# A change to a kernel

A Trainium2 kernel in raw Bass. Each change is traced through the code before it is run; then its result is given, and at the end why.

## The inputs

From the reference program:

~~~python
D_MODEL = 1024
BATCH = 1
SEQ = 256
DEPTH = 2
GRID_W = 64
CTX_LEN = 256
HEAD_DIM = 64
N_HEADS_TOTAL = D_MODEL // HEAD_DIM
A_HEADS = N_HEADS_TOTAL // 2
A_KV_HEADS = A_HEADS // 4
A_REP = A_HEADS // A_KV_HEADS
B_HEADS = N_HEADS_TOTAL // 4
C_HEADS = N_HEADS_TOTAL // 4
DIFF_DIM = HEAD_DIM // 2
WIN_H_MAX = 8
WIN_W = 16
Q_BLOCK = 128
FFN_DIM = ((8 * D_MODEL // 3 + 127) // 128) * 128
ROPE_THETA = 10000.0
EPS = 1e-6
IN_SIZES = (A_HEADS * HEAD_DIM, A_KV_HEADS * HEAD_DIM, A_KV_HEADS * HEAD_DIM,
            B_HEADS * HEAD_DIM, B_HEADS * HEAD_DIM, B_HEADS * HEAD_DIM,
            C_HEADS * HEAD_DIM, C_HEADS * HEAD_DIM, C_HEADS * HEAD_DIM)
IN_COLS = A_HEADS * HEAD_DIM + 2 * A_KV_HEADS * HEAD_DIM + 3 * B_HEADS * HEAD_DIM + 3 * C_HEADS * HEAD_DIM
N_META = 16
BLOCK = 128
N_PAD = BLOCK - N_META
FOX_HEADS = 8
FOX_HEAD_DIM = D_MODEL // 16
FOX_WIDTH = FOX_HEADS * FOX_HEAD_DIM
GLA_HEADS = 4
GLA_WIDTH = D_MODEL // 2
GLA_DK = GLA_DV // 2
def setup_inputs(seed=0):
    out = dict(first_inputs(seed))
    for name, value in second_inputs(seed + 1).items():
        if name != "x":
            out[name + "_2"] = value
    return out
def setup_inputs(seed=0):
    import zlib
    import numpy as np
    out = dict(_drawn_inputs(seed))
    spreads = {}
    factors = {'g_norm1': 8.0,
     'gq_a': 8.0,
     'gk_a': 8.0,
     'gq_b': 8.0,
     'gk_b': 8.0,
     'rpb_b': 8.0,
     'gq_c': 8.0,
     'gk_c': 8.0,
     'lambda_q1': 6.446,
     'lambda_k1': 5.477,
     'lambda_q2': 5.983,
     'lambda_k2': 3.208,
     'g_subln': 22.815,
     'g_norm2': 5.505,
     'conv_b': 5.971,
     'g_gla_out_2': 95.966,
     'g_post_ffn1_2': 24.032,
     'g_pre_ffn2_2': 22.549,
     'g_post_ffn2_2': 45.577,
     'w_alpha_up_2': 4.149,
     'b_alpha_2': 8.0,
     'b_f_2': 64.0,
     'g_pre_ffn1_2': 8.0,
     'g_pre_mix_2': 8.0,
     'g_post_mix_2': 26.657}
    for name, (base, spread) in spreads.items():
        noise = np.random.default_rng([zlib.crc32(name.encode()), seed]).standard_normal(out[name].shape)
        drawn = base * np.exp(spread * noise) if base else spread * noise
        out[name] = __import__('jax').numpy.asarray(drawn.astype(out[name].dtype))
    for name, factor in factors.items():
        out[name] = (out[name] * factor).astype(out[name].dtype)
    return out
~~~

## The kernel

This version passes the check below. Parts that the changes do not touch are left out, as marked.

~~~python
import math
from contextlib import ExitStack
import numpy as np
import concourse.bass as bass
from concourse import mybir
F32 = mybir.dt.float32
F32R = mybir.dt.float32r
I32 = mybir.dt.int32
ALU = mybir.AluOpType
ACT = mybir.ActivationFunctionType
AX = mybir.AxisListType
P = 128
D = 1024
KT = D // P
FT = 22
TX = 256
TC = 256
T1 = TX + TC
NMETA = 16
T2 = NMETA + TX
EPS = 1e-6
NEG = -1e30
RING = 4
CH = KT * P
ADA_RING = 4
AHEAD = 3
GROUP = 3
X0 = T1 - TX
X2 = X0 - NMETA
BANK = 512
# ... lines 31 to 36 stand in the diff
MIX_DENSE, MIX = 41, 49
FIRST_GV, FIRST_FV, FIRST_FQK, FIRST_GR, FIRST_GATE = 5, 9, 13, 21, 25
Z_AT, DIAG_AT, EDGE_AT, LEV_AT, FOX_AT, GLA_AT, SILU_AT = 4, 6, 9, 10, 16, 18, 31
FOX_PER, FOX_END = (3, 2), (12, 20)
_ROWS1 = (("b_ada", 48), ("g_norm1", 8), ("g_norm2", 8), ("conv_w", 132), ("conv_b", 44), ("gq_a", 1), ("gk_a", 1),
          ("gq_b", 1), ("gk_b", 1), ("gq_c", 1), ("gk_c", 1), ("g_subln", 1), ("lambda_q1", 1), ("lambda_k1", 1),
          ("lambda_q2", 1), ("lambda_k2", 1))
# ... lines 44 to 47 left out
    for rows in (_ROWS1, _ROWS2):
        for layer in range(2):
            for name, count in rows:
                at[name, layer] = n
                n += count
    return at, -(-n // P) * P
def mix_order():
# ... lines 55 to 60 stand in the diff
    def over(self, base, d):
        return self.i * (self.unroll // d) + (base + self.k) // d
def steps(eng, n, unroll, peel=0):
    turns = n // unroll
    if turns - peel < 2:
        peel = turns
    for i in range(peel):
        for k in range(unroll):
            yield Step(i, k, unroll)
    if turns > peel:
        with eng.Fori(peel, turns) as i:
            for k in range(unroll):
                yield Step(i, k, unroll)
    for k in range(n - turns * unroll):
        yield Step(turns, k, unroll)
class Stage:
    def __init__(self, name, source, n, tiles, n0, g0):
        self.name, self.source, self.n, self.tiles, self.n0, self.g0 = name, source, n, tiles, n0, g0
# ... lines 79 to 102 left out
def build_program(nc, io):
    stages, n_chunks = plan()
    row, n_rows = vector_rows()
    ctx = ExitStack()
    with ctx:
# ... lines 108 to 117 left out
        base = nc.sbuf_base - slab_bytes if nc.sbuf_base >= slab_bytes else 0
        xT = sb("xT", [P, KT, T1])
        hH = sb("hH", [P, KT, T1], F32R)
        hL = sb("hL", [P, KT, T1], F32R)
# ... lines 122 to 126 left out
        cols = sb("cols", [P, n_rows])
        eps_col = sb("eps_col", [P, 1])
        mod = sb("mod", [P, NADA, 2])
        amod = sb("amod", [P, 2, KT, 2])
# ... lines 131 to 149 left out
        nh32 = sb("nh32", [P, KT, T1])
        top[0] = ffn_top + 4 * 2 * T1
        nsq = sb("nsq", [P, 2, T1])
        nrstd = sb("nrstd", [P, 2, T1])
# ... lines 154 to 169 left out
        ada_raw = nc.alloc_sbuf_tensor_at("ada_raw", [P, ADA_RING, CH], F32, offset=base + top[0])
# ... lines 171 to 179 left out
        ada_rows = sb("ada_rows", [P, 4 * P])
        silu_first = sb("silu_first", [P, KT, 32])
# ... lines 182 to 236 left out
        sp = sb("sp", [P, 3, 2, T2])
# ... lines 238 to 244 left out
        ps = ctx.enter_context(nc.psum_tensor("ps", [P, 8, BANK], F32))
# ... lines 246 to 248 left out
        ada_loaded = [sem(f"ada_loaded{s}") for s in range(ADA_RING)]
# ... lines 250 to 252 left out
        ada_row_ready = sem("ada_row_ready")
        ada_turned = sem("ada_turned")
# ... lines 255 to 276 left out
        mod_ready = sem("mod_ready")
# ... lines 278 to 281 left out
        root_ready = sem("root_ready")
# ... lines 283 to 285 left out
        t_ready = sem("t_ready")
        hh_ready = sem("hh_ready")
        h_ready = sem("h_ready")
# ... lines 289 to 382 left out
        norms = {}
# ... lines 384 to 388 left out
        before = None
# ... lines 390 to 399 left out
        split_before, post_before = {}, {}
# ... lines 401 to 407 left out
        def segments(n):
            if n.T == T1:
                return ((0, TX, 0, X0, X0), (TX, TC, 1, 0, 0))
            return ((0, TX, 0, X0, 0),)
        def xs(k, lo):
            return xT[:, k, X2 + lo:T1]
        class PairStep:
            def __init__(self, l, n, idx, qt, m, ends):
# ... lines 416 to 423 left out
                for c in range(2):
                    r0, n = 64 * c, 64
# ... lines 426 to 433 left out
                    else:
                        keys, tile = [h[:, 5 + p, :] for h in (qkH, qkL)], p
                        self.v.append(384 + 64 * (2 * (p - 6) + c))
                        r0, n = r0 + 32 * m, 32
# ... lines 438 to 475 left out
        def head_chunk(l, i):
            st, j = (S[f"k{l}"], i) if i < 5 else (S[f"q{l}"], i - 5)
            return st, Step(0, j, 8), (st.g0 + j) % 4, head_tiles(l)[i]
        SUMS = {3: (0, 1), 4: (2, 3), **{c: (c - 1,) for c in range(5, 14)}}
        TURNS = {4: (0,), 5: (1, 2, 3), **{c: (c - 2,) for c in range(6, 15)}}
        def ada_hook(h):
            return ADA_FIRST + 2 * h, ADA_FIRST + 2 * h + 1
        def roped_by(l, i):
            return N_ROPE * l + ropes_before[i] + 1
        S = stages
# ... lines 486 to 492 left out
            return bank_free[g % 4], g // 4 + 2
        ADA_GROUPS = NADA // 4
        block = ctx.enter_context(nc.Block())
        @block.sync
        def _(sp):
            sp.dma_start(rows_in[:], io["rows"].rearrange("(g p) c -> p g c", p=P)).then_inc(rows_loaded, 16)
# ... lines 499 to 509 stand in the diff
                down = st.name.startswith("down")
                for s in steps(sp, st.n, 12 if down else RING):
                    if st.n0 == 0 and s.j < EARLY:
                        continue
                    slot = (st.n0 + s.k) % RING
                    sp.wait_ge(l_split, st.n0 + s.j + 1)
                    if down:
                        part = s.k % 3
                        size = DOWN_PARTS[part] * P
                        src = w[bass.ds(s.over(0, 3), 1), :, part * CH:part * CH + size].rearrange("o p c -> (o p) c")
                    else:
                        size = CH
                        src = w[bass.ds(s.j + first, 1)].rearrange("o p c -> (o p) c")
                    sp.dma_start(raw[:, slot, 0:size], src).then_inc(raw_loaded[slot], 16)
            out = io["out"].rearrange("(k p) t -> p k t", p=P)
            for q in range(4):
                sp.wait_ge(last_pair, q + 1)
                sp.dma_start(out[:, 2 * q:2 * q + 2], xT[:, 2 * q:2 * q + 2, X0:T1]).then_inc(out_done, 16)
            sp.wait_ge(out_done, 64)
        @block.gpsimd
        def _(pool):
            pool.dma_start(ident[:], io["ident"]).then_inc(tables_loaded, 16)
            pool.dma_start(xT[:, :, X0:T1], io["xT"].rearrange("(k p) t -> p k t", p=P)).then_inc(x_loaded, 16)
            pool.dma_start(xT[:, :, 0:TC], io["ctxT"].rearrange("(k p) t -> p k t", p=P)).then_inc(x_loaded, 16)
            for l in range(2):
                def attention_tables():
                    pool.dma_start(band[:], io["band"]).then_inc(attn_tables, 16)
                    for qt in range(2):
                        for r in range(2):
                            first = 3 - (2 * qt + r)
                            pool.dma_start(bias_b[64 * r:64 * r + 64, qt].rearrange("p h (k c) -> p h k c", c=64),
                                           io["rpb"][l, :, :, first:first + 4, :]).then_inc(attn_tables, 16)
                if l == 0:
                    pool.wait_ge(ada_used, ADA_FIRST)
                else:
                    pool.wait_ge(h_ready, 8 * (2 * l + 1))
                pool.dma_start(blocks[:], io["blocks"]).then_inc(head_tables, 16)
                pool.dma_start(rope[:], io["rope"]).then_inc(head_tables, 16)
                if l == 0:
                    for j in range(ADA_FIRST, NADA):
                        pool.wait_ge(ada_used, j - 3 if j < ADA_FIRST + 2 else j - 1)
                        pool.dma_start(ada_raw[:, j % 2, :], io["w_ada"][0, j]).then_inc(ada_rest_loaded[j % 2], 16)
# ... lines 552 to 555 left out
                for st in pair_steps(l):
                    pool.wait_ge(pair_inv, st.g + 1)
                    for c in range(2):
                        w = probs[:, st.g % 4, c, 0:st.nk]
                        last = pool.tensor_scalar(w, w, hinv[:, st.g % 4, c:c + 1], lam[:, l, 6:7] if st.m else 1.0, ALU.mult,
                                                  ALU.mult)
                    last.then_inc(pair_scaled, 1)
                if l == 0:
                    for j in range(NADA):
                        pool.wait_ge(ada_used, NADA + j)
                        pool.dma_start(ada_next[:], io["w_ada"][1, j]).then_inc(ada_next_loaded, 16)
            pool.wait_ge(h_ready, 24)
            pool.dma_start(xT[:, :, X2:X0], io["metaT"].rearrange("(k p) t -> p k t", p=P)).then_inc(meta_loaded, 16)
            for l in range(2):
                pool.wait_ge(y_ready, y_tiles[f"down1_{l}"] + 8)
                for dst, name in ((mask[:, T2 - P:T2], "causal"), (lmask[:], "lmask"), (wal[32:48], "wal%d" % l)):
                    src = io["w_alpha"][l].rearrange("r (t c) -> r t c", c=P) if name.startswith("wal") else io[name]
                    pool.dma_start(dst, src).then_inc(mix_tables, 16)
        @block.tensor
        def _(pe):
            def product(out, a_h, a_l, b_h, b_l, start, stop):
                pe.matmul(out, a_h, b_h, start=start, stop=False)
                pe.matmul(out, a_h, b_l, start=False, stop=False)
# ... lines 579 to 590 stand in the diff
                        pe.matmul(ps[:, bank, lo:T], w_h, src[0][:, k, lo:T], start=k == 0, stop=False)
                        pe.matmul(ps[:, bank, lo:T], w_l, src[0][:, k, lo:T], start=False, stop=False)
                    pe.wait_ge(low, base + k + 1)
                    for slot, bank in tiles:
                        last = pe.matmul(ps[:, bank, lo:T], tile_w(slot, k)[0], src[1][:, k, lo:T], start=False, stop=k == KT - 1)
                        if k == KT - 1:
                            last.then_inc(chunk_used, 1)
            def feature_major(st, T, src=(hH, hL), peel=0, after=None, skip=0, mid=None, lo=0):
                for s in steps(pe, st.n, RING, peel=max(peel, skip > 0)):
                    if isinstance(s.j, int) and s.j < skip:
                        continue
                    slot, bank = (st.n0 + s.k) % RING, (st.g0 + s.k) % 4
                    pe.wait_ge(l_split, RING + st.n0 + s.j + 1)
                    pe.wait_ge(bank_free[bank], s.over(st.g0, 4) + 1)
                    for k in range(KT):
                        last = product(ps[:, bank, lo:T], *tile_w(slot, k), src[0][:, k, lo:T], src[1][:, k, lo:T],
# ... lines 607 to 612 left out
            def token_major(st, tiles, hook):
                for i, (j, w) in enumerate(groups(st)):
                    slot, banks = (st.n0 + j) % RING, [(st.g0 + j + i) % 4 for i in range(w)]
# ... lines 616 to 626 left out
            def ada_chunk(bank, t, chunk, pad):
                for k in range(KT):
                    j = 32 * (k % 4)
                    last = pe.matmul(ps[j:j + 32, bank, t * P:(t + 1) * P], pad[:, k, :], chunk[:, k * P:(k + 1) * P],
                                     start=k < 4, stop=k >= 4)
                last.then_inc(ada_used, 1)
            def turn_rows(bank, g, rows):
                for t in range(4):
                    last = pe.matmul(ps[:, bank, bass.ds(g * 8 + 2 * t, 2)], rows[:, t * P:(t + 1) * P], ada_sel[:],
                                     start=True, stop=True)
                last.then_inc(ada_turned, 1)
            def next_ada_first(s):
                if s.j >= 4 + GROUP:
                    return
                if s.j == 4:
                    pe.wait_ge(ada_row_ready, ADA_GROUPS + 1)
# ... lines 643 to 646 left out
            def next_ada(s):
                g = s.i + 1
                if s.k == 0:
                    pe.wait_ge(ada_row_ready, ADA_GROUPS + g)
# ... lines 651 to 654 left out
            def down(st, T, src, p0, lo=0):
                for s in steps(pe, st.n, 12):
                    slot, bank, part = (st.n0 + s.k) % RING, (st.g0 + s.k // 3) % 4, s.k % 3
# ... lines 658 to 667 left out
            def norm(n):
                pe.wait_ge(sq_added, (KT - 2) * (n.idx + 1))
                pe.matmul(ps[:, 5, 0:n.T], ones[:], n.nrstd[:, 0, 0:n.T], start=True, stop=False)
                pe.wait_ge(sq_ready, 8 * n.idx + 8)
                pe.matmul(ps[:, 5, 0:n.T], ones[:], n.nsq[:, 1, 0:n.T], start=False, stop=True).then_inc(ss_ready, 1)
# ... lines 673 to 677 left out
            def pair_attention(l):
# ... lines 679 to 699 left out
                def values(st):
                    pe.wait_ge(even_copied, st.g + 1)
                    pe.wait_ge(odd_copied, st.g + 1)
                    if l == 0 and st.g == 0:
                        pe.wait_ge(mod_ready, 2)
# ... lines 705 to 729 left out
            pe.sem_inc(chunk_used, RING)
# ... lines 731 to 740 left out
            for l in range(2):
                tq = T1 if l == 0 else TX
                n = norms["n1", l]
                if l == 1:
                    norm(n)
                else:
                    pe.wait_ge(silu_c_ready, 1)
                    for j in range(ADA_FIRST):
                        g, slot = j // 4, j % ADA_RING
# ... lines 750 to 763 stand in the diff
                    g = (ADA_FIRST + 2 * h) // 4
                    if h % 2 == 0:
                        pe.wait_ge(ada_row_ready, g)
                        if h:
                            turn_rows(7, g - 1, ada_rows)
                    for j in ada_hook(h):
                        pe.wait_ge(ada_rest_loaded[j % 2], 16 * (h + 1))
                        ada_chunk(6, j % 4, ada_raw[:, j % 2, :], silu_first)
                tiles = head_tiles(l)
                def head_sums(i):
                    _, _, size, _, T = tiles[i]
# ... lines 775 to 786 left out
                    pe.matmul(ps[:, 5, 0:TX], blocks[:, 2, :], qk[:, tiles[i][0], 0:TX], start=True, stop=True).then_inc(rot_ready, 1)
                def in_values(i, t):
                    if i == 0 and t == 3:
                        head_sums(N_HEADT - 1)
                        rest_ada(11)
                        rotated(N_HEADT - 2)
                    if i and t % 2:
# ... lines 794 to 800 stand in the diff
                    slot = (st.n0 + s.j) % RING
                    pe.wait_ge(l_split, RING + st.n0 + s.j + 1)
                    pe.wait_ge(bank_free[bank], (st.g0 + s.j) // 4 + 1)
                    for k in range(KT):
                        last = product(ps[:, bank, 0:T], *tile_w(slot, k), hH[:, k, 0:T], hL[:, k, 0:T], k == 0, k == KT - 1)
                    last.then_inc(chunk_used, 1)
                    head_sums(SUMS[i][0])
# ... lines 808 to 813 left out
                if l == 0:
                    pe.wait_ge(ada_row_ready, ADA_GROUPS)
                    turn_rows(7, ADA_GROUPS - 1, ada_rows)
# ... lines 817 to 832 left out
                if l == 0:
                    pe.wait_ge(ada_row_ready, 2 * ADA_GROUPS)
                    turn_rows(7, ADA_GROUPS - 1, ada_next_rows)
            def mix(l):
                st, n = S[f"mix_{l}"], norms["pre_mix", l]
                def dense(ci):
                    kind, di = ORDER[ci]
                    slot = (st.n0 + ci) % RING
# ... lines 841 to 855 left out
                def out_tiles(kind, j, slot):
                    high, low = (foxHL[:, 0:4], foxHL[:, 4:8]) if kind == "fox" else (glaH[:], glaL[:])
# ... lines 858 to 930 left out
                def cross():
                    pe.wait_ge(xlev_ready, 8 * l + 1)
                    pe.wait_ge(lev_read, 8 * l + 1)
                    for h in range(4):
                        p0, t = (h % 2) * 64, h // 2
                        k0 = edge[p0:p0 + 64, 0, t, 0:NMETA]
# ... lines 937 to 1025 left out
        def _(act):
            links = [0]
            def link(ins):
                links[0] += 1
                ins.then_inc(act_chain, 1)
                act.wait_ge(act_chain, links[0])
            def split(st, s, ahead=AHEAD):
                base = st.n0 + ahead
                if isinstance(s.j, int) and base + s.j >= n_chunks:
                    return
                slot = (base + s.k) % RING
                act.wait_ge(raw_loaded[slot], s.over(base, RING) * 16 + 16)
                act.wait_ge(chunk_used, base + s.j + 1)
                act.activation(wh[:, slot, :], raw[:, slot, :], ACT.Copy).then_inc(h_split, 1)
# ... lines 1040 to 1045 left out
            def modulated(n):
                base = 8 * split_before[n.idx]
                for k in range(KT):
                    act.wait_ge(t_ready, base + k + 1)
                    for t0, tn, c, _, _ in segments(n):
                        ins = act.activation(hH[:, k, t0:t0 + tn], n.nh32[:, k, t0:t0 + tn], ACT.Identity,
                                             bias=mod[:, (24 if n.which else 0) + k, c:c + 1])
# ... lines 1053 to 1070 left out
            def pair_attention(l):
# ... lines 1072 to 1079 left out
                def exps(st):
# ... lines 1081 to 1083 left out
                    for c in range(2):
                        last = act.activation(probs[:, st.g % 4, c, 0:st.nk], ps[:, 2 * (st.g % 2) + c, 0:st.nk], ACT.Exp,
                                              bias=hmax[:, st.g % 2, c:c + 1], accum_out=hsum[:, st.g % 4, c:c + 1])
# ... lines 1087 to 1121 left out
            def silus(st, p0, lo):
# ... lines 1123 to 1126 left out
                for s in steps(act, st.n, RING, peel=1):
# ... lines 1128 to 1130 left out
                    pair = s.over(0, 2)
# ... lines 1132 to 1137 left out
            def values_to_sbuf(st, dst, tiles, after):
                for which, (j, w) in enumerate(groups(st)):
# ... lines 1140 to 1142 left out
                    for i in range(w):
                        bank, t0, tn = (st.g0 + j + i) % 4, i * 2, min(4 // w, tiles - i * 2)
# ... lines 1145 to 1148 left out
            def mix(l):
# ... lines 1150 to 1159 left out
                for ci in range(MIX):
# ... lines 1161 to 1199 left out
                    if 0 <= h < 4 and odd:
# ... lines 1201 to 1203 left out
                        act.activation(grs[:, lo:], ps[:, 7, lo:T2], ACT.Ln, bias=eps_col[:]).then_inc(gla_ln, 1)
                        act.wait_ge(gla_ln, 4 * l + h + 1)
                        act.activation(grs[:, lo:], grs[:, lo:], ACT.Exp, scale=-0.5).then_inc(gla_rs, 1)
                    if ci == Z_AT + 1:
# ... lines 1208 to 1210 left out
                        for t in range(2):
                            ins = act.activation(z2[:, 0, t, :], ps[:, 6 + t, 0:T2], ACT.Identity, bias=col("b_alpha_2", l, t))
                        link(ins)
                        ins = act.activation(z5[0:8, 1, :], z5[0:8, 0, :], ACT.Abs)
                        link(act.activation(z2[:, 1], z2[:, 0], ACT.Abs))
                        act.sem_inc(z_in, 1)
# ... lines 1217 to 1219 left out
                        act.activation(z2[:, 1], z2[:, 2], ACT.Ln, bias=1.0).then_inc(z_ln, 1)
# ... lines 1221 to 1264 left out
            link(act.activation(silu_c[:], cols[:, 0:16].rearrange("p (s k) -> p k s", s=2), ACT.Silu))
            act.activation(silu_first[:, :, 0:2], silu_c[:], ACT.Copy).then_inc(silu_c_ready, 1)
            for l in range(2):
                n = norms["n1", l]
                if l == 0:
                    act.preload_act_table_set("natural_log_exp_and_others")
                    act.wait_ge(lam_sum, 1)
                    act.activation(lam[:, :, 2:4], ps[:, 6, 0:4].rearrange("p (l c) -> p l c", c=2), ACT.Exp).then_inc(lam_exp, 1)
# ... lines 1273 to 1283 stand in the diff
                    g, T = N_HEADT * l + i, tiles[i][4]
                    act.wait_ge(head_ss, g + 1)
                    if i >= 2:
                        act.wait_ge(head_n, g - 1)
                    act.activation(hln[:, i % 2, 0:T], ps[:, 4, 0:T], ACT.Ln, bias=eps_col[:]).then_inc(head_ln, 1)
                    act.wait_ge(head_ln, g + 1)
                    act.activation(hrs[:, i % 2, 0:T], hln[:, i % 2, 0:T], ACT.Exp, scale=-0.5).then_inc(head_rs, 1)
                def head_high(i):
                    t, turned, T = tiles[i][0], tiles[i][3], tiles[i][4]
                    act.wait_ge(head_n, N_HEADT * l + i + 1)
                    if turned is not None:
# ... lines 1295 to 1302 left out
                for i in range(N_HEADT):
                    st, s, bank, (t, _, _, _, T) = head_chunk(l, i)
# ... lines 1305 to 1343 left out
                for s in steps(act, st.n, RING, peel=1):
                    bank, r, part = (st.g0 + s.k) % 4, (s.k // 2) % 2, s.k % 2
                    pair = s.over(0, 2)
                    split(st, s)
                    wait_tile(st, s)
                    if part == 0 and not (isinstance(pair, int) and pair < 2):
                        act.wait_ge(act32_ready, p0 + pair - 1)
                    tap, b = row["conv_w", l] + 44 + FT * part, row["conv_b", l] + FT * part
                    act.activation(conv[:, r, part, 0:tq], ps[:, bank, 0:tq], ACT.Identity,
                                   bias=cols[:, bass.ds(pair + b, 1)],
                                   scale=cols[:, bass.ds(pair + tap, 1)]).then_inc(conv_mid, 1)
                    if part == 1:
                        if not (isinstance(pair, int) and pair == 0):
                            round_act(s.k // 2 + 1, pair - 1)
                        act.wait_ge(conv_done, p0 + pair + 1)
# ... lines 1359 to 1376 left out
            for l in range(2):
                def ffn(which):
# ... lines 1379 to 1383 left out
                    for s in steps(act, st.n, 12, peel=2 * (st.n0 + st.n == n_chunks)):
                        split(st, s)
                        if s.k % 3 == 2:
# ... lines 1387 to 1391 left out
                            act.activation(y2[:, tile, lo:].rearrange("p a t -> p (a t)"), ps[:, bank, lo:T2], ACT.Copy,
                                           scale=gains2[:, l, 2 * which - 2, tile]).then_inc(bank_free[bank], 1)
                    act.drain()
                    act.sem_inc(y_ready, 8)
# ... lines 1396 to 1412 left out
                act.sem_inc(y_ready, 8)
# ... lines 1414 to 1420 left out
        def _(dve):
            links = [0]
            def link(ins):
                links[0] += 1
                ins.then_inc(dve_chain, 1)
                dve.wait_ge(dve_chain, links[0])
            def split(st, s, ahead=AHEAD):
                base = st.n0 + ahead
                if isinstance(s.j, int) and base + s.j >= n_chunks:
                    return
                slot = (base + s.k) % RING
                dve.wait_ge(h_split, base + s.j + 1)
                dve.tensor_tensor(wl[:, slot, :], raw[:, slot, :], wh[:, slot, :].bitcast(F32),
                                  ALU.subtract).then_inc(l_split, 1)
# ... lines 1435 to 1440 left out
            def add_square(n):
# ... lines 1442 to 1447 left out
                ins = dve.tensor_tensor(n.nrstd[:, 0, n.lo:T], n.nsq[:, 0, n.lo:T] if k == 1 else n.nrstd[:, 0, n.lo:T],
                                        n.nsq[:, k % 2 if ring else k, n.lo:T], ALU.add)
                if ring:
                    ins.then_inc(sq_added, 1)
                elif k == KT - 2:
                    ins.then_inc(sum_ready, 1)
                else:
                    link(ins)
            def transition(p, n=None, st=None):
                g0 = 8 * post_before[p.idx]
                dve.wait_ge(root_ready, p.idx + 1)
                def scaled(k):
                    dve.tensor_tensor(p.nh32[:, k, p.lo:], y2[:, k, p.lo:], p.rstd, ALU.mult).then_inc(post_t, 1)
                def added(k):
                    dve.wait_ge(post_t, g0 + k + 1)
                    dve.tensor_tensor(xs(k, p.lo), p.nh32[:, k, p.lo:], xs(k, p.lo), ALU.add).then_inc(x_tile, 1)
# ... lines 1464 to 1473 left out
                dve.sem_inc(x_ready, 1)
                if n:
                    rest(n, KT - 1)
                    split(st, Step(0, 0, RING))
                    for _ in range(KT - 2):
                        add_square(n)
                    split(st, Step(0, 1, RING))
                    dve.wait_ge(root_ready, n.idx + 1)
            def last_norm(p):
                dve.wait_ge(root_ready, p.idx + 1)
                rstd = p.rstd.unsqueeze(1).to_broadcast([P, 2, TX])
                def scaled(q):
                    t = slice(2 * q, 2 * q + 2)
                    dve.tensor_tensor(p.nh32[:, t, p.lo:], y2[:, t, p.lo:], rstd, ALU.mult).then_inc(last_scaled, 1)
                scaled(0)
                for q in range(4):
                    if q < 3:
                        scaled(q + 1)
                    t = slice(2 * q, 2 * q + 2)
                    dve.wait_ge(last_scaled, q + 1)
                    dve.tensor_tensor(xT[:, t, X0:T1], p.nh32[:, t, p.lo:], xT[:, t, X0:T1], ALU.add).then_inc(last_pair, 1)
            def rest(n, k):
# ... lines 1496 to 1522 stand in the diff
                    split(st, s)
                    if per == 3 and s.k % 3 != 2:
                        continue
                    t = s.over(0, 3) if per == 3 else s.j
                    bank = (st.g0 + (s.k // 3 if per == 3 else s.k)) % 4
                    wait_tile(st, s)
                    segs = ((0, TX, 0, X0), (TX, TC, 1, 0)) if T == T1 else ((0, TX, 0, X0),)
                    for t0, tn, c, x0 in segs:
                        x = xT[:, bass.ds(t, 1), x0:x0 + tn].rearrange("p a t -> p (a t)")
                        g = mod[:, bass.ds(t + gate, 1), c:c + 1].rearrange("p a c -> p (a c)")
                        last = dve.scalar_tensor_tensor(x, ps[:, bank, t0:t0 + tn], g, x, ALU.mult, ALU.add)
# ... lines 1534 to 1536 left out
                dve.sem_inc(x_ready, 8)
            def next_ada_rows(g):
                dve.wait_ge(ada_used, g * 4 + (NADA + 4))
                dve.wait_ge(ada_turned, g + ADA_GROUPS)
                dve.tensor_copy(ada_next_rows[:], ps[:, 4, :]).then_inc(ada_row_ready, 1)
            def pair_attention(l):
# ... lines 1543 to 1546 left out
                for i in range(n + 7):
                    if 9 <= i and i - 9 < n and run[i - 9].last and run[i - 9].diff:
                        st = run[i - 9]
                        dve.wait_ge(diff_h, 2 * l + st.idx + 1)
                        dve.tensor_tensor(hL[:, st.p, 0:tq], csum[:, 0:tq], hH[:, st.p, 0:tq].bitcast(F32),
                                          ALU.subtract).then_inc(diff_l, 1)
# ... lines 1553 to 1568 left out
                    if 5 <= i < n + 5 and run[i - 5].last and not run[i - 5].diff:
                        st = run[i - 5]
                        dve.wait_ge(pair_h, 6 * l + st.idx - 1)
                        dve.tensor_tensor(hL[:, st.p, 0:tq], ps[:, st.bank, 0:tq], hH[:, st.p, 0:tq].bitcast(F32),
                                          ALU.subtract).then_inc(pair_l, 1)
                    if 8 <= i and i - 8 < n and run[i - 8].last and run[i - 8].diff:
                        st = run[i - 8]
                        dve.wait_ge(diff_rs, 2 * l + st.idx + 1)
                        dve.scalar_tensor_tensor(csum[:, 0:tq], csum[:, 0:tq], qgain[:, l, 6:7], crs, ALU.mult,
                                                 ALU.mult).then_inc(diff_n, 1)
            def mix(l):
# ... lines 1580 to 1612 left out
                def decayed(lev):
# ... lines 1614 to 1617 left out
                    for c0, n in spans(lev):
                        dlo, dup = halves(dec[:, 0], c0, n, b)
                        xlo, xup = halves(xlev[:, lev % 2], c0, n, b)
                        klo, _ = halves(k, c0, n, b)
                        _, qup = halves(q, c0, n, b)
# ... lines 1623 to 1638 left out
                def edges():
# ... lines 1640 to 1644 left out
                    dve.tensor_tensor(dec[:, 1, :, 0:P], ends[1].to_broadcast([P, 2, P]), cb[:, :, 144:272],
                                      ALU.add).then_inc(dec_in, 1)
# ... lines 1647 to 1683 left out
                def evict(pos):
# ... lines 1685 to 1691 left out
                    src, scale = ps[:, bank, lo:T2], 1.0
# ... lines 1693 to 1708 left out
                    dve.scalar_tensor_tensor(dst, src, scale, rstd_mix[:, lo:], ALU.mult, ALU.mult).then_inc(mix_evicted, 1)
                for ci in range(MIX):
# ... lines 1711 to 1728 left out
                    if 0 <= h < 4 and rest == 0:
                        dve.wait_ge(gla_rs, 4 * l + h + 1)
                        dve.scalar_tensor_tensor(gsb[:, h, late:], osb[:, h % 2, late:], col("g_gla_out_2", l, h), grs[:, late:], ALU.mult,
                                                 ALU.mult).then_inc(gla_n, 1)
# ... lines 1733 to 1768 left out
                    if 0 <= p < 4 and rest == 0:
                        dve.wait_ge(fox_h, 4 * l + p + 1)
                        dve.tensor_tensor(foxHL[:, 4 + p, late:], ps[:, 6, late:T2], foxHL[:, p, late:].bitcast(F32),
                                          ALU.subtract).then_inc(fox_l, 1)
                    if ci == SILU_AT + 1:
                        dve.wait_ge(gr_silu, l + 1)
                        dve.tensor_tensor(gsb[:, :, late:], gsb[:, :, late:], gr[:, :, late:], ALU.mult).then_inc(gla_m, 1)
                    if ci == SILU_AT + 3:
                        dve.wait_ge(gla_h, l + 1)
                        dve.tensor_tensor(glaL[:, :, late:], gsb[:, :, late:], glaH[:, :, late:].bitcast(F32), ALU.subtract).then_inc(gla_l, 1)
# ... lines 1779 to 1788 left out
            dve.sem_inc(consts_set, 1)
            dve.sem_inc(l_split, RING)
            for b in range(4):
                dve.sem_inc(bank_free[b], 1)
# ... lines 1793 to 1799 left out
            dve.sem_inc(cols_ready, 1)
# ... lines 1801 to 1811 left out
            for l in range(2):
                dve.tensor_scalar(lam[:, l, 6:7], lam[:, l, 4:5], 0.6 * math.exp(-0.3 * l) - 0.8, None, ALU.add)
            for l in range(2):
                def modulation(t0, t1, groups):
                    dve.wait_ge(ada_turned, ADA_GROUPS * l + groups)
                    products = ps[:, 7, 2 * t0:2 * t1].rearrange("p (t c) -> p t c", c=2)
                    r = row["b_ada", l]
                    link(dve.tensor_tensor(mod[:, t0:t1], products,
                                           cols[:, r + t0:r + t1].unsqueeze(2).to_broadcast([P, t1 - t0, 2]), ALU.add))
                    for w, name in ((0, "g_norm1"), (1, "g_norm2")):
                        if t0 <= 24 * w + 8 < t1:
                            r = row[name, l]
                            last = dve.scalar_tensor_tensor(amod[:, w], mod[:, 24 * w + 8:24 * w + 16, :], 1.0,
                                                            cols[:, r:r + KT].unsqueeze(2).to_broadcast([P, KT, 2]), ALU.add,
                                                            ALU.mult)
                    link(last)
                    dve.sem_inc(mod_ready, 1)
                def ada_rows_of(g, bank):
                    dve.wait_ge(ada_used, 4 * g + 4)
                    if g:
                        dve.wait_ge(ada_turned, g)
                    dve.tensor_copy(ada_rows[:], ps[:, bank, :]).then_inc(ada_row_ready, 1)
# ... lines 1834 to 1854 stand in the diff
                    dve.wait_ge(head_rs, N_HEADT * l + i + 1)
                    dve.scalar_tensor_tensor(qk[:, t, 0:T], qk[:, t, 0:T], qgain[:, l, gcol:gcol + 1], hrs[:, i % 2, 0:T],
                                             ALU.mult, ALU.mult).then_inc(head_n, 1)
                def head_roped(i):
                    t, which = tiles[i][0], tiles[i][3]
                    if which is None:
                        return
                    b = ropes_before[i] % 2
                    dve.wait_ge(rot_ready, roped_by(l, i))
                    dve.tensor_tensor(rtmp[:, b, 0], qk[:, t, 0:TX], rope[:, 2 * which], ALU.mult)
                    link(dve.tensor_tensor(rtmp[:, b, 1], ps[:, 5, 0:TX], rope[:, 2 * which + 1], ALU.mult))
                    dve.tensor_tensor(qk[:, t, 0:TX], rtmp[:, b, 0], rtmp[:, b, 1], ALU.add).then_inc(roped, 1)
                def head_low(i):
                    t, T = tiles[i][0], tiles[i][4]
                    dve.wait_ge(qk_high, N_HEADT * l + i + 1)
                    dve.tensor_tensor(qkL[:, t, 0:T], qk[:, t, 0:T], qkH[:, t, 0:T].bitcast(F32), ALU.subtract).then_inc(qk_low, 1)
                for i in range(N_HEADT):
                    st, s, _, _ = head_chunk(l, i)
# ... lines 1873 to 1923 left out
                def rest_act(back, j):
                    dve.wait_ge(actH_ready, p0 + j + 1)
                    one = (slice(None), bass.ds(j, 1), slice(0, tq))
                    dve.tensor_tensor(actL[one].rearrange("p a t -> p (a t)"), act32[:, back % 2, 0:tq],
                                      actH[one].rearrange("p a t -> p (a t)").bitcast(F32), ALU.subtract).then_inc(actL_ready, 1)
                for s in steps(dve, st.n, RING, peel=1):
                    bank, r, part = (st.g0 + s.k) % 4, (s.k // 2) % 2, s.k % 2
                    pair = s.over(0, 2)
# ... lines 1932 to 1939 left out
                    dve.scalar_tensor_tensor(y[:, :, 1:TX], v[:, :, 0:TX - 1], cols[:, bass.ds(pair + w0, 1)],
                                             y[:, :, 1:TX], ALU.mult, ALU.add).then_inc(conv_tap, 1)
                    dve.wait_ge(conv_tap, g + 1)
                    ins = dve.scalar_tensor_tensor(y[:, :, 0:TX - 1], v[:, :, 1:TX], cols[:, bass.ds(pair + w0 + 88, 1)],
                                                   y[:, :, 0:TX - 1], ALU.mult, ALU.add)
                    ins.then_inc(bank_free[bank], 1)
                    if part == 1:
                        dve.drain()
                        dve.sem_inc(conv_done, 1)
                        if not (isinstance(pair, int) and pair == 0):
                            rest_act(s.k // 2 + 1, pair - 1)
                        dve.wait_ge(silu_ready, p0 + pair + 1)
                        dve.tensor_tensor(act32[:, r, 0:tq], conv[:, r, 0, 0:tq], conv[:, r, 1, 0:tq],
                                          ALU.mult).then_inc(act32_ready, 1)
# ... lines 1954 to 1965 left out
            dve.wait_ge(root_ready, norms["pre_ffn1", 0].idx + 1)
            for l in range(2):
                def ffn(which):
# ... lines 1969 to 1971 left out
                    def rest_act(back, j):
                        dve.wait_ge(actH_ready, p0 + j + 1)
                        one = (slice(None), bass.ds(j, 1), slice(lo, T2))
                        dve.tensor_tensor(actL2[one].rearrange("p a t -> p (a t)"), act32b[:, back % 2, lo:],
                                          actH2[one].rearrange("p a t -> p (a t)").bitcast(F32),
                                          ALU.subtract).then_inc(actL_ready, 1)
                    for s in steps(dve, st.n, RING, peel=1):
                        if not presplit(st, s, st):
                            split(st, s)
                        pair = s.over(0, 2)
                        bank, r = (st.g0 + s.k) % 4, (s.k // 2) % 2
                        wait_tile(st, s)
                        if s.k % 2 == 0:
                            dve.tensor_tensor(silu2[:, r, lo:], ps[:, bank, lo:T2], rstd,
                                              ALU.mult).then_inc(bank_free[bank], 1)
                            continue
                        if not (isinstance(pair, int) and pair < 2):
                            dve.wait_ge(actL_ready, p0 + pair - 1)
# ... lines 1990 to 2077 left out
    both = lambda w: np.stack([packed(w[l]) for l in range(2)])
# ... lines 2079 to 2094 left out
    for which in (1, 2):
# ... lines 2096 to 2098 left out
def kernel(**inputs):
# ... lines 2100 to 2103 left out
    arrays, io = {}, {}
    for name, a in {**laid_out(given), **constant_tables()}.items():
        a = np.ascontiguousarray(a)
        arrays[f"in_{name}"] = a
        io[name] = nc.dram_tensor(f"in_{name}", a.shape, mybir.dt.from_np(a.dtype), kind="ExternalInput").ap()
    io["out"] = nc.dram_tensor("out_x", (D, TX), F32, kind="ExternalOutput").ap()
# ... lines 2110 to 2112 left out
~~~

## The check

Each version is built for the chip and then run in the instruction-level simulator with its race detector on. The run must end, and the outputs must be finite and agree with the reference within bounds. A version can fail by a data race, a semaphore race, a deadlock, NaN or inf, wrong values, a read of memory that it has not written, or a refusal by the build. The simulator fills memory that was never written with NaN and refuses most reads of bytes that still belong to an earlier tile.

## Change 1, to the kernel above

~~~diff
--- before.py
+++ after.py
@@ -31,6 +31,7 @@
 NADA = 6 * KT
 ADA_FIRST = 2 * KT
 EARLY = 3
+RAW_AT = 6
 DOWN_PARTS = (8, 8, 6)
 TILES2 = ((0, 16), (16, 128), (144, 128))
 GLA_LEVELS = 7
@@ -55,6 +56,8 @@
     tail = [("fox", 0), ("dense", 33), ("fox", 1), ("dense", 34), ("fox", 2), ("dense", 35), ("fox", 3), ("dense", 36),
             ("gla", 0), ("dense", 37), ("gla", 1), ("dense", 38), ("dense", 39), ("gla", 2), ("dense", 40), ("gla", 3)]
     return [("dense", i) for i in range(33)] + tail
+def first_chunk(j):
+    return KT * (j % 2) + j // 2
 class Step:
     def __init__(self, i, k, unroll):
         self.i, self.k, self.unroll, self.j = i, k, unroll, i * unroll + k
@@ -499,11 +502,11 @@
             for j in range(ADA_FIRST):
                 if j >= ADA_RING:
                     sp.wait_ge(ada_used, j - ADA_RING + 1)
-                if j == ADA_FIRST - 4:
+                if j == RAW_AT:
                     for c in range(EARLY):
                         sp.wait_ge(l_split, c + 1)
                         sp.dma_start(raw[:, c, :], io["w_qk"][0, KT + c]).then_inc(raw_loaded[c], 16)
-                sp.dma_start(ada_raw[:, j % ADA_RING, :], io["w_ada"][0, j]).then_inc(ada_loaded[j % ADA_RING], 16)
+                sp.dma_start(ada_raw[:, j % ADA_RING, :], io["w_ada"][0, first_chunk(j)]).then_inc(ada_loaded[j % ADA_RING], 16)
             for st in stages.values():
                 w = io[st.source[0]][st.source[1]]
                 first = st.source[2] if len(st.source) > 2 else 0
@@ -579,12 +582,12 @@
                 return pe.matmul(out, a_l, b_h, start=False, stop=stop)
             def tile_w(slot, t):
                 return wh[:, slot, t * P:(t + 1) * P], wl[:, slot, t * P:(t + 1) * P]
-            def first_group(st, high, low, base, src=(hH, hL), lo=0, T=T2):
+            def first_group(st, high, low, base, src=(hH, hL), lo=0, T=T2, ks=range(KT)):
                 tiles = [((st.n0 + c) % RING, (st.g0 + c) % 4) for c in range(GROUP)]
                 for c, (slot, bank) in enumerate(tiles):
                     pe.wait_ge(l_split, RING + st.n0 + c + 1)
                     pe.wait_ge(bank_free[bank], (st.g0 + c) // 4 + 1)
-                for k in range(KT):
+                for k in ks:
                     pe.wait_ge(high, base + k + 1)
                     for slot, bank in tiles:
                         w_h, w_l = tile_w(slot, k)
@@ -750,14 +753,18 @@
                         if j % 4 == 0 and g >= 2:
                             pe.wait_ge(ada_row_ready, g - 1)
                         pe.wait_ge(ada_loaded[slot], 16 * (j // ADA_RING + 1))
-                        ada_chunk(g % 2, j % 4, ada_raw[:, slot, :], silu_first)
-                        if j == ADA_FIRST - 5:
+                        ada_chunk(3 + g % 2, j % 4, ada_raw[:, slot, :], silu_first)
+                        if j == 2 * 4:
                             norm(n)
                         if j % 4 == 3 and g >= 1:
                             pe.wait_ge(ada_row_ready, g)
                             turn_rows(7, g - 1, ada_rows)
+                        if j == 3 * 4 - 1:
+                            first_group(S["k0"], hh_ready, h_ready, 0, T=T1, ks=range(0, 2))
+                    first_group(S["k0"], hh_ready, h_ready, 0, T=T1, ks=range(2, 4))
                     pe.wait_ge(ada_row_ready, ADA_FIRST // 4)
                     turn_rows(7, ADA_FIRST // 4 - 1, ada_rows)
+                    first_group(S["k0"], hh_ready, h_ready, 0, T=T1, ks=range(4, KT))
                 def rest_ada(h):
                     if l == 1:
                         return
@@ -794,7 +801,8 @@
                         rest_ada(10 + 2 * i + t // 2)
                         if i == 1 and t == 1:
                             rotated(N_HEADT - 1)
-                first_group(S[f"k{l}"], hh_ready, h_ready, 8 * split_before[n.idx], T=T1)
+                if l == 1:
+                    first_group(S["k1"], hh_ready, h_ready, 8 * split_before[n.idx], T=T1)
                 rest_ada(0)
                 for i in range(GROUP, N_HEADT):
                     st, s, bank, (_, _, _, _, T) = head_chunk(l, i)
@@ -1273,11 +1281,12 @@
                     act.wait_ge(x_loaded, 32)
                     for k in range(KT):
                         square(n, k)
+                    for c in range(AHEAD - 1):
+                        split(Stage("", None, 0, 0, 0, 0), Step(0, c, RING), 0)
                 root(n)
                 tq = T1 if l == 0 else TX
                 if l == 0:
-                    for c in range(AHEAD):
-                        split(Stage("", None, 0, 0, 0, 0), Step(0, c, RING), 0)
+                    split(Stage("", None, 0, 0, 0, 0), Step(0, AHEAD - 1, RING), 0)
                 modulated(n)
                 tiles = head_tiles(l)
                 def head_root(i):
@@ -1496,27 +1505,30 @@
                 dve.wait_ge(hh_ready, 8 * split_before[n.idx] + k + 1)
                 dve.scalar_tensor_tensor(hL[:, k, n.lo:T2], xs(k, n.lo), col(n.which, n.layer, k), hH[:, k, n.lo:T2].bitcast(F32), ALU.mult,
                                          ALU.subtract).then_inc(h_ready, 1)
+            def scaled(n, k):
+                for t0, tn, c, x0, r0 in segments(n):
+                    ins = dve.scalar_tensor_tensor(n.nh32[:, k, t0:t0 + tn], xT[:, k, x0:x0 + tn],
+                                                   amod[:, n.which, k, c:c + 1], n.nrstd[:, 1, r0:r0 + tn], ALU.mult,
+                                                   ALU.mult)
+                ins.then_inc(t_ready, 1)
+            def shifted(n, k):
+                base = 8 * split_before[n.idx]
+                dve.wait_ge(t_ready, base + k + 1)
+                dve.wait_ge(hh_ready, base + k + 1)
+                for t0, tn, c, _, _ in segments(n):
+                    ins = dve.scalar_tensor_tensor(hL[:, k, t0:t0 + tn], n.nh32[:, k, t0:t0 + tn],
+                                                   mod[:, (24 if n.which else 0) + k, c:c + 1],
+                                                   hH[:, k, t0:t0 + tn].bitcast(F32), ALU.add, ALU.subtract)
+                ins.then_inc(h_ready, 1)
             def norm(n, before_scale=None):
                 if before_scale:
                     before_scale()
                 dve.wait_ge(root_ready, n.idx + 1)
-                base = 8 * split_before[n.idx]
                 for k in range(KT + 1):
                     if k < KT:
-                        for t0, tn, c, x0, r0 in segments(n):
-                            ins = dve.scalar_tensor_tensor(n.nh32[:, k, t0:t0 + tn], xT[:, k, x0:x0 + tn],
-                                                           amod[:, n.which, k, c:c + 1], n.nrstd[:, 1, r0:r0 + tn], ALU.mult,
-                                                           ALU.mult)
-                        ins.then_inc(t_ready, 1)
+                        scaled(n, k)
                     if k >= 1:
-                        j = k - 1
-                        dve.wait_ge(t_ready, base + j + 1)
-                        dve.wait_ge(hh_ready, base + j + 1)
-                        for t0, tn, c, _, _ in segments(n):
-                            ins = dve.scalar_tensor_tensor(hL[:, j, t0:t0 + tn], n.nh32[:, j, t0:t0 + tn],
-                                                           mod[:, (24 if n.which else 0) + j, c:c + 1],
-                                                           hH[:, j, t0:t0 + tn].bitcast(F32), ALU.add, ALU.subtract)
-                        ins.then_inc(h_ready, 1)
+                        shifted(n, k - 1)
             def add_gated(st, l, gate, T, unroll, then):
                 per = unroll // 4 if unroll == 12 else 1
                 for s in steps(dve, st.n, unroll, peel=2):
@@ -1834,21 +1846,41 @@
                 def rest_rows(h):
                     if l == 0 and h % 2:
                         ada_rows_of((ADA_FIRST + 2 * h) // 4, 6)
-                def first_modulation():
-                    modulation(0, ADA_FIRST if l == 0 else NADA, ADA_FIRST // 4 if l == 0 else ADA_GROUPS)
+                def first_modulation(g):
+                    dve.wait_ge(ada_turned, g + 1)
+                    pair, r, gain = slice(2 * g, 2 * g + 2), row["b_ada", 0], row["g_norm1", 0] + 2 * g
+                    shift_scale = mod[:, 0:2 * KT].rearrange("p (v k) c -> p k v c", v=2)[:, pair]
+                    bias = cols[:, r:r + 2 * KT].rearrange("p (v k) -> p k v", v=2)[:, pair]
+                    for i in range(2):
+                        turned = ps[:, 7, 8 * g + 4 * i:8 * g + 4 * i + 4].rearrange("p (v c) -> p v c", c=2)
+                        last = dve.tensor_tensor(shift_scale[:, i], turned, bias[:, i].unsqueeze(2).to_broadcast([P, 2, 2]), ALU.add)
+                    link(last)
+                    link(dve.scalar_tensor_tensor(amod[:, 0, pair], mod[:, KT + 2 * g:KT + 2 * g + 2, :], 1.0,
+                                                  cols[:, gain:gain + 2].unsqueeze(2).to_broadcast([P, 2, 2]), ALU.add, ALU.mult))
                 if l == 0:
                     n = norms["n1", 0]
                     dve.wait_ge(tables_loaded, 16)
                     link(dve.tensor_reduce(ada_sel[:], ident[:].rearrange("p (j c) -> p c j", c=32)[:, 0:2, :], AX.X, ALU.add))
-                    ada_rows_of(0, 0)
+                    ada_rows_of(0, 3)
                     for _ in range(KT - 2):
                         add_square(n)
-                    ada_rows_of(1, 1)
-                    ada_rows_of(2, 0)
-                    for c in range(AHEAD):
+                    ada_rows_of(1, 4)
+                    for c in range(AHEAD - 1):
                         split(Stage("", None, 0, 0, 0, 0), Step(0, c, RING), 0)
-                    ada_rows_of(3, 1)
-                norm(norms["n1", l], before_scale=first_modulation)
+                    dve.wait_ge(root_ready, 1)
+                    for g in range(ADA_FIRST // 4):
+                        first_modulation(g)
+                        scaled(n, 2 * g)
+                        scaled(n, 2 * g + 1)
+                        if g == 0:
+                            split(Stage("", None, 0, 0, 0, 0), Step(0, AHEAD - 1, RING), 0)
+                        shifted(n, 2 * g)
+                        shifted(n, 2 * g + 1)
+                        if g < 2:
+                            ada_rows_of(g + 2, 3 + g % 2)
+                    dve.sem_inc(mod_ready, 1)
+                else:
+                    norm(norms["n1", 1], before_scale=lambda: modulation(0, NADA, ADA_GROUPS))
                 tiles = head_tiles(l)
                 def head_scaled(i):
                     t, gcol, _, _, T = tiles[i]
~~~

### Trace

1. Hunks in order.
- `RAW_AT = 6`, and `first_chunk(j) = 8*(j%2) + j//2`.
- SP: the `raw` slots 0..2 load at j=6 instead of 12, and `w_ada` chunks come in the new order through the `ada_raw` ring.
- `first_group` gains `ks`.
- PE: first `ada_chunk` groups move from banks 0/1 to 3/4. `norm(n)` (bank 5) moves from j=11 to j=8. `first_group(S["k0"])` is cut into ks 0..1, 2..3 and 4..7 around `turn_rows(7, ..)`. The later call stays for l=1 only.
- ACT: splits 0 and 1 go before `root`, split 2 after it.
- DVE: `scaled` and `shifted` are factored out of `norm`.
- DVE: `first_modulation(g)` handles one group of bank 7, interleaved with `scaled`, `shifted` and `ada_rows_of`.

2. Does the new chunk order match the new modulation? For j=0..3 the chunks are 0, 8, 1, 9. For j=12..15 they are 6, 14, 7, 15. `turn_rows` puts chunk t of group g at columns 8g+2t. `turned` for i takes 8g+4i..+4 as (v, c): v=0 is shift 2g+i and v=1 is scale 8+2g+i. `shift_scale[:, i]` is [P,2,2] with v stepping 8 tiles, and `bias[:, i]` broadcasts to [P,2,2]. `amod[:, 0, pair]` reads `mod[:, 8+2g:10+2g]`. The 16 columns are each written once with matching shapes. Later chunks keep the plain order, and `modulation(0, NADA, ..)` serves l=1. The values agree.

3. SP and raw loads. At j=6 SP has passed `wait_ge(ada_used, 3)`, and `l_split` is 4 from `dve.sem_inc(l_split, RING)`, so waits 1..3 pass. `raw_loaded[c]` still receives one 16. ACT split c waits for 16, and `chunk_used >= c+1` is met by `pe.sem_inc(chunk_used, RING)`. The ada ring is unchanged: j waits for `ada_used >= j-3`.

4. Can the new PE order hang?
- PE j=0..3; DVE `ada_rows_of(0,3)` waits for `ada_used` 4 and gives `ada_row_ready` 1. At j=7 PE turns group 0.
- At j=8 PE waits for `ada_row_ready` 1, issues the chunk and runs norm, which needs `sq_added` 6 and `sq_ready` 8. DVE adds follow `ada_rows_of(0)`, and the ACT squares precede its splits.
- At j=11 PE waits for `ada_row_ready` 2. DVE gives it at `ada_used` 8 and `ada_turned` 1, before its splits. PE turns group 1, then wants `l_split` 5, 6, 7.
- Splits 0 and 1 need ACT only. The third needs ACT past `root`, whose sum PE issued at j=8. DVE g=0 needs `ada_turned` 1, so `l_split` reaches 7 and `h_ready` 2.
- `ada_rows_of(2,3)` needs `ada_used` 12 and `ada_turned` 2, both already issued. PE j=15 needs `ada_row_ready` 3 and turns group 2.
- DVE g=1 gives `h_ready` 4, then `ada_rows_of(3,4)` needs 16 and 3. PE ks 2..3 ends, waits for 4 and turns group 3. DVE g=2 and g=3 need 3 and 4, and PE ks 4..7 completes.
No cycle exists.

5. Are banks 3 and 4 safe? Group 2 overwrites bank 3 after `ada_row_ready >= 1`; group 3 overwrites bank 4 after 2. Head chunk 3 writes bank 3, and head sums write bank 4, after PE has waited for `ada_row_ready` 4. The copies of both banks are therefore complete. Earlier users of these banks in the prologue are left out; PE waits for `silu_c_ready` first, and that follows a read of `cols`.

6. Does accumulation in banks 0..2 survive the cut? Only k=0 carries `start=True`, and by the Trainium skill's PSUM page that clears its own bank only. The intervening matmuls write banks 3, 4 and 7. `stop` and `chunk_used` come at k=7 once. This closes.

7. Is `mod` ordered for ACT? `link(last)` waits for the addition, the second `link` for `amod`, then `scaled` raises `t_ready`, which ACT awaits before using the bias. Later groups write other columns. `mod_ready` still rises once here, and the printed PE waiter wants 2. `ada_rows` is rewritten only after `ada_turned >= g`. `nh32` is now written while `ada_raw` slots are live. Slots 0 and 1 were already refilled from `ada_used` 13 during the old norm; where slots 2 and 3 lie against `nh32` is left out.

8. Bank 7 had one DVE read after all four turns. Now reads and turns interleave. What orders `first_modulation(0)` against `turn_rows(7, 1, ada_rows)`?
- The DVE read of columns 0..7 follows `ada_turned >= 1` and `root_ready >= 1`.
- The PE write of columns 8..15 follows `ada_row_ready >= 2`, raised by `ada_rows_of(1, 4)`, which stands before the read in DVE's stream.
- The read does not wait for `ada_turned` 2, and the PE write waits for nothing that follows the read.
The two are unordered in both directions.

9. The middle trip repeats it. `ada_rows_of(2, 3)` raises `ada_row_ready` to 3 and releases `turn_rows(7, 2, ..)`. DVE's next read of bank 7 is `first_modulation(1)`, waiting only for `ada_turned >= 2`. Group 3: `ada_rows_of(3, 4)` releases the last turn while `first_modulation(2)` wants only 3. The last read waits for 4, and no turn follows until `ada_row_ready` 5, so it is ordered.

10. Does column separation save these pairs? Bytes 0..31 and 32..63 of the bank are disjoint, so no value is overwritten. The Trainium skill's PSUM page says a TensorE write and a VectorE read of one bank and quadrant at once collide even on disjoint columns, and calls for guarding by bank. Both accesses span all partitions. Timing does not separate the first pair by any wait: the root chain starts at j=8 and the turn comes at j=11, both a few microseconds on.

11. Weighing. Value layout, hang order, ring slots, banks 3/4 and accumulation close. The remaining fault is bank 7: three turns unordered with three DVE reads. It depends on bank granularity or actual overlap being judged, so it is possible, not certain, on a given schedule. If accesses are compared by bytes only, the version would pass. The forecast is a PSUM bank conflict between `turn_rows(7, 1, ..)` and `first_modulation(0)`.

Verdict before the run: it fails with a data race (chance of passing: 45 in 100).

### Result

The version failed with a data race.

~~~text
PsumBankConflict: PSUM bank conflict (core 0): DVE READ(ps) and the earlier PE WRITE(ps) both use PSUM bank 7, partitions 0-31, and nothing orders them: the earlier instruction is PE instruction #110 and engine DVE is only synchronized with PE instructions through #85.
Prior Instruction I-2149 :  PE Matmult wait:S[ada_row_ready]>=2 out=[dt.float32@ps_set+3592:[[4096, 128], [1, 2]]] in=[dt.float32@ada_sel_63_set:[[2, 128], [1, 2]], dt.float32@ada_rows_96_set:[[512, 128], [1, 128]]] start_tensor_calc=True stop_tensor_calc=True tile_size=(128, 128) tile_position=(0, 0) 
Current Instruction I-17142 : DVE TensorTensor wait:S[ada_turned]>=1 out=[dt.float32@mod_59_set:[[96, 128], [16, 2], [1, 2]]] in=[dt.float32@ps_set+3584:[[4096, 128], [1, 4]], dt.float32@cols_57_set+16:[[640, 128], [8, 2], [0, 2]]] op=AluOpType.add 
~~~

## Trying a fix

Steps 8 and 9 found it: PE's write at `ps_set+3592` is `turn_rows(7, 1, ada_rows)`, and DVE's read at 3584 is `first_modulation(0)`, with `ada_turned` 1 and `root_ready` 1 behind it, but not `ada_turned` 2. Each read must await the next released turn; `ada_rows_of(g + 2, ..)` already holds back the one after.

~~~diff
--- before.py
+++ after.py
@@ -1848,5 +1848,5 @@
                         ada_rows_of((ADA_FIRST + 2 * h) // 4, 6)
                 def first_modulation(g):
-                    dve.wait_ge(ada_turned, g + 1)
+                    dve.wait_ge(ada_turned, min(g + 2, ADA_FIRST // 4))
                     pair, r, gain = slice(2 * g, 2 * g + 2), row["b_ada", 0], row["g_norm1", 0] + 2 * g
                     shift_scale = mod[:, 0:2 * KT].rearrange("p (v k) c -> p k v c", v=2)[:, pair]
~~~

Reads 0 to 3 now wait for turns 2, 3, 4 and 4, so each follows the turn it could meet. Turns 2 and 3 stay behind reads 0 and 1 through `ada_row_ready` 3 and 4. No cycle arises: turn 2 needs `h_ready` 2 from group 0, and turn 3 needs `h_ready` 4 from group 1. The remaining risk is the earlier writing of `nh32` beside `ada_raw` slots 2 and 3, whose placement is left out. Chance of passing: 80 in 100.

The patched version passed the check.

The numbers 2, 3, 4 and 4 above are counts of `ada_turned`; with turns numbered from 0, as in the sentences after it, reads 0 to 3 wait for turns 1, 2, 3 and 3. The run confirms that the raised wait orders bank 7 in the simulator; it was not run on a chip. It shows no fault from the `nh32` placement, whose lines are left out.

The patch cures the fault. It gives up overlap: `first_modulation(0)` can no longer run beside chunks j=9..11; it already waited for `root_ready`, which follows chunk 8 through `norm(n)`. "Each read must await the next released turn" is too strong: PE could instead wait for `t_ready` 2g before turn g.

## Why change 1 failed

The deciding rule is bank granularity. It is in the message, and the Trainium skill's PSUM page agrees: a TensorE write and a VectorE read at once on one bank and quadrant collide even on disjoint columns, with an error and mostly wrong data read. A chip would be harmed whenever the two overlap in time; how often is not run.

Before the change one `modulation` waited for all four turns and then read the bank.

The trace in hindsight. The forecast was right. Step 8 decided it, step 10 gave the bank rule, and the result settles step 11's doubt whether accesses are judged by bank or by bytes.

Step 6 is false in "The intervening matmuls write banks 3, 4 and 7": between the cuts only group 3 runs, in bank `3 + g % 2` = 4, and the turns write bank 7, so banks 4 and 7. Its conclusion stands.

Step 7 is false in "refilled from `ada_used` 13": Pool first passes `pool.wait_ge(ada_used, ADA_FIRST)`, so 16.

Steps 5 and 7 left earlier bank users and the `nh32` placement to omitted lines; the patched version showed no fault there. Step 10's "a few microseconds on" was a guess.

To carry over. When VectorE or ScalarE reads of a PSUM bank are interleaved with TensorE writes to the same bank and quadrant, check for each read and write that could meet that the read waits for the write, or that the write waits for something signalled once that read has completed, or that the write goes to another bank or other quadrants; disjoint columns do not help.
